# A change to a kernel

A Trainium2 kernel in raw Bass. Each change is traced through the code before it is run; then its result is given, and at the end why.

## The inputs

From the reference program:

~~~python
D_MODEL = 1024
BATCH = 1
SEQ = 256
DEPTH = 2
GRID_W = 64
CTX_LEN = 256
N_MIXERS = 4
EPS = 1e-6
ROPE_THETA = 10000.0
Q_BLOCK = 128
FNET_GROUPS = 8
FNET_GROUP_DIM = D_MODEL // FNET_GROUPS
DIFF_HEAD_DIM = 64
DIFF_HEADS = D_MODEL // (2 * DIFF_HEAD_DIM)
HGRN_EXPAND = 128
HGRN_HEADS = D_MODEL // HGRN_EXPAND
HGRN_HEAD_V = D_MODEL // HGRN_HEADS
HGRN_FORGET_DIM = HGRN_HEADS * HGRN_EXPAND
HGRN_CHUNK = 64
GQA_HEAD_DIM = 128
GQA_Q_HEADS = D_MODEL // GQA_HEAD_DIM
GQA_KV_HEADS = 2
GQA_GROUP = GQA_Q_HEADS // GQA_KV_HEADS
D_FF = -(-8 * D_MODEL // (3 * 256)) * 256
N_FNET_LAYERS = len(range(0, DEPTH, N_MIXERS))
N_DIFF_LAYERS = len(range(1, DEPTH, N_MIXERS))
N_HGRN_LAYERS = len(range(2, DEPTH, N_MIXERS))
N_GQA_LAYERS = len(range(3, DEPTH, N_MIXERS))
DEPTH_2 = 1
D_MIX = D_MODEL
D_LRU = D_MIX // 2
LRU_HEADS = 8
LRU_HEAD_DIM = D_LRU // LRU_HEADS
CONV_WIDTH = 4
LRU_C = 8.0
D_GLA = D_MIX - D_LRU
GLA_HEADS = 4
GLA_DV = D_GLA // GLA_HEADS
TOP_K = 2
def setup_inputs(seed=0):
    out = dict(first_inputs(seed))
    for name, value in second_inputs(seed + 1).items():
        if name != "x":
            out[name + "_2"] = value
    return out
def setup_inputs(seed=0):
    import zlib
    import numpy as np
    out = dict(_drawn_inputs(seed))
    spreads = {}
    factors = {'diff_q_gain': 3.458,
     'diff_k_gain': 4.78,
     'lru_br_2': 18.485,
     'lru_bi_2': 3.961,
     'gla_ba_2': 8.0,
     'b_coarse_2': 8.0,
     'b_fine_2': 8.0,
     'diff_subln_gain': 2.671}
    for name, (base, spread) in spreads.items():
        noise = np.random.default_rng([zlib.crc32(name.encode()), seed]).standard_normal(out[name].shape)
        drawn = base * np.exp(spread * noise) if base else spread * noise
        out[name] = __import__('jax').numpy.asarray(drawn.astype(out[name].dtype))
    for name, factor in factors.items():
        out[name] = (out[name] * factor).astype(out[name].dtype)
    return out
~~~

## The kernel

This version passes the check below. Parts that the changes do not touch are left out, as marked.

~~~python
import math
from contextlib import ExitStack
import numpy as np
import concourse.bass as bass
from concourse import mybir
F32 = mybir.dt.float32
F32R = mybir.dt.float32r
I32 = mybir.dt.int32
U32 = mybir.dt.uint32
ALU = mybir.AluOpType
ACT = mybir.ActivationFunctionType
AX = mybir.AxisListType.X
P = 128
D = 1024
KC = 8
# ... lines 16 to 19 left out
NE = 32
NP = NE // 2
EPS = 1e-6
LAM_INIT = 0.8 - 0.6 * math.exp(-0.3 * 1)
BW = 2048
# ... lines 25 to 73 left out
STREAM = [("ada", 0, 0, k) for k in range(6)]
FRONT = {0: [(0, 6), (0, 7)] + [(1, k) for k in range(5)], 1: [(1, k) for k in range(5, 8)], 2: [(2, k) for k in range(5)], 3: [(2, k) for k in range(5, 8)]}
_first = BLK["fin", 0, 0]
for _m, _t in enumerate(SPLIT):
    STREAM.append(_t)
    if 1 <= _m - _first <= 24:
        STREAM.append(("ada", 1) + divmod(_m - _first - 1, 8))
    if _t[0] == "fnet":
        STREAM += [("ada", 0, s, k) for s, k in FRONT.get(_t[1], ())]
    for _after, _s, _ks in ((("din", DIN[1]), 0, range(3)), (("din", DIN[2]), 0, (3,)), (("din", DIN[3]), 0, (4,)), (("din", DIN[4]), 0, (5,)),
# ... lines 84 to 86 left out
        if _t == _after:
            STREAM += [("ada", 2, _s, k) for k in _ks]
NPRE = len(STREAM)
MOE = []
for _p in range(NP + 1):
    if _p < NP:
# ... lines 93 to 95 left out
STREAM += MOE
PLACE = {t: n for n, t in enumerate(STREAM)}
NBLK = len(STREAM)
# ... lines 99 to 105 left out
class Signal:
    def __init__(self, sem, events):
        self.sem, self.value, self.count, self.total = sem, {}, 0, len(events)
# ... lines 109 to 111 left out
    def at(self, *name):
        return self.sem, self.value[name]
    def up(self, *name):
        self.count += 1
        assert self.value[name] == self.count, name
        return self.sem, 1
    def end(self):
        return self.sem, self.total
class Chain:
    def __init__(self, sem):
        self.sem, self.count = sem, 0
    def up(self):
        self.count += 1
        return self.sem, 1
    def now(self):
        return self.sem, self.count
def program(nc, wblk, cols_d, cons_d, small_d, wa2_d, xin_d, xnat_d, dft_d, rope_d, out_d):
    ctx = ExitStack()
    with ctx:
        def sb(name, shape, dt=F32):
            return ctx.enter_context(nc.sbuf_tensor(name, shape, dt))
        def sem(name):
            return ctx.enter_context(nc.semaphore(name))
        def signal(name, events):
            return Signal(sem(name), events)
# ... lines 137 to 199 left out
        hM = sb("hTm", [P, KC, L])
# ... lines 201 to 235 left out
            return rope[:, RAT[name][0]:RAT[name][1]]
        def modcol(layer, s, chunk6, c):
            o = s * 48 + chunk6 * 8 + c
            return mod[:, layer, o:o + 1]
        eps = lcol[:, 60:61]
        ident, ones = con("ident"), con("ones")
        LAT, CX = (0, L), (L, L2)
        NORM_N = (L2, L2, L2, L, L, L, L)
        NORM_SQ = (None, chunks(FHID[0]), part(att, 0, KC, L2), part(att, 2048, KC, L), narrow(FHID[1]), sq5, xg[:, 0, :, :])
        NORM_STREAMS = ((LAT, CX), (LAT, CX), (LAT, CX), (LAT,), (LAT,), (LAT,), (LAT,))
        NORM_MOD = ((0, 0), (0, 3), (1, 0), (1, 3), (2, 0), (2, 3), None)
        NORM_GAIN = (("ng", 0), ("ng", 8), ("ng", 16), ("ng", 24), ("gmix", 0), ("gffn", 0), ("gfin", 0))
        NORM_A = {}
        for r in range(6):
            for s in range(len(NORM_STREAMS[r])):
                o = 8 * len(NORM_A)
                NORM_A[r, s] = amod[:, o:o + 8]
        NORM_A[6, 0] = col("gfin", 0, 8)
# ... lines 254 to 259 stand in the diff
        s_tile = [sem(f"tile{t}_landed") for t in range(4)]
        FILL = [14, 7, 8, 9, 10, 11, 12, 13] + [(NPRE + i) % RING for i in range(RING)] + [4, 5, 6]
        slots, landings, uses = {}, {}, {}
        for n in range(NBLK):
            i = n - NPRE
            slot = n % RING if i < 0 else FILL[i % RING2]
            uses[slot] = uses.get(slot, 0) + 1
            slots[n], landings[n] = slot, uses[slot]
        def landed(tag):
            n = PLACE[tag]
            return s_ring[slots[n]], 16 * landings[n]
        def block_of(tag):
            slot = slots[PLACE[tag]]
            if slot == 14:
                return small[:, NSM - 1024:NSM + 1024]
            return ring[:, slot, :] if slot < RING else ring2[:, slot - RING, :] if slot < 13 else flat(tmp)
        s_hi = signal("weights_high", [(m, h) for m in range(len(SPLIT)) for h in range(4)])
        s_lov = signal("weights_low_dve", [(m, h) for m in range(len(SPLIT)) for h in dve_quarters(m)])
        s_log = signal("weights_low_pool", [(m, h) for m in range(len(SPLIT)) for h in pool_quarters(m)])
        def quarter(m, h):
            n = width(SPLIT[m]) // 4
            r = slice(h * n, (h + 1) * n)
            return block_of(SPLIT[m])[:, r], whi[:, m % 2, r], wlo[:, m % 2, r]
        events = []
        for m, t in enumerate(SPLIT):
            if t[0] in ("fnet", "fin"):
                mine = [[t + (0,)], [t + (1,)]]
            elif t[0] == "fout":
                kn = 4 if t[3] < 5 else 2
                mine = [[t[:3] + (4 * t[3] + kk,)] for kk in range(kn)]
# ... lines 290 to 293 left out
            elif t[0] == "din":
                mine = [[t + (0,)], [t + (1,)]]
            else:
                mine = [[t]]
            mine[-1].append(("done", m))
            events += mine
        s_wmm = signal("weight_products", events)
        s_cond = signal("conditions_ready", [("c0",), ("c2",)])
        s_zero = signal("cleared", [("cact",), ("eps",), ("pick",), ("lx",), ("sT",)])
        events = []
        for n, (layer, s) in enumerate(SETS):
            mine = [[("sum", n)]] if layer == 1 else [[(n, k)] for k in range(8)]
            mine[-1].append(("rows", n))
            events += mine
        s_adam = signal("ada_products", events)
        s_adv = signal("ada_weighted", [(n, k) for n in (3, 4, 5) for k in range(8)])
        s_arow = signal("ada_rows", [(n,) for n in range(9)])
        s_adat = signal("ada_columns", [(n,) for n in range(9)])
# ... lines 312 to 319 stand in the diff
        s_ny = signal("normed", triples)
        s_nh = signal("normed_high", [t for t in triples if t[0] < 6])
        s_nl = signal("normed_low", [t for t in triples if 1 <= t[0] < 5])
        s_xsum = signal("token_squares", [(t,) for t in range(4)])
        s_xroot = signal("token_roots", [(0,)])
        s_fs = signal("token_waves_scaled", [(t,) for t in range(4)])
        s_a0 = signal("fnet_scales", [(0,)])
        s_d1 = signal("dft_tokens", [(c,) for c in range(KC)])
        s_za = signal("spectrum_scaled_act", [(c,) for c in range(0, KC, 2)])
        s_zv = signal("spectrum_scaled_dve", [(c,) for c in range(1, KC, 2)])
        s_dc = signal("spectrum_shifted", [(c,) for c in range(KC)])
        s_d2 = signal("dft_channels", [(c,) for c in range(KC)])
        s_d2q = signal("dft_sines_kept", [(c,) for c in range(KC)])
        s_d2s = signal("dft_joined", [(c,) for c in range(KC)])
        s_d2h = signal("dft_high", [(c,) for c in range(KC)])
        s_d2l = signal("dft_low", [(c,) for c in range(KC)])
        s_fna = signal("fnet_out", [(c,) for c in range(KC)])
        s_fnx = signal("fnet_added", [(c, s) for c in range(KC) for s in range(2)])
# ... lines 338 to 377 left out
                                    ("in", 3), ("in", 8), ("oh", 0), ("oh", 1), ("oh", 2), ("oh", 3), ("lh", 0), ("lh", 1), ("lh", 2), ("lh", 3),
                                    ("groot",), ("in", 9), ("mh", 0), ("mh", 1)])
        s_xv = signal("mixer_dve", [("wll",), ("lam",), ("glr",), ("rate",), ("z",), ("gs",), ("cv", 0), ("cv", 1), ("gq",), ("gk",), ("gb",), ("cv", 2), ("cv", 3),
                                    ("gv", 0), ("qd",), ("kd",), ("gv", 1), ("la",), ("st", 0), ("st", 1), ("st", 2), ("u0",), ("u",)]
                      + [("sc", t2, h) for t2 in range(2) for h in range(4)] + [("scan", c) for c in range(4)] + [("ll", c) for c in range(4)]
                      + [("gdiag",), ("gm", 0), ("ml", 0), ("gm", 1), ("ml", 1)])
        s_xg = signal("mixer_pool", [("ke",), ("gx",)] + [("y", c) for c in range(4)] + [("osq", 0), ("osq", 1)])
        s_mxx = signal("mixer_added", [(c,) for c in range(KC)])
        TURN = ((0, 0), (1, 0), (0, 1), (1, 1))
        s_a5 = signal("router_gains", [("gain",), ("rows",), ("const",), ("rstd",)])
        s_cr = signal("router_constant", [("cr",)])
        s_z = signal("tokens_scaled", [(c,) for c in range(KC)])
        s_lg = signal("router_logits", [("lg",)])
        s_htr = signal("tokens_turned", TURN)
        s_hth = signal("tokens_high", TURN)
        s_htl = signal("tokens_low", TURN)
        s_gexp = signal("group_exp", [(t2,) for t2 in range(2)])
        s_texp = signal("top_exp", [(t2,) for t2 in range(2)])
# ... lines 396 to 402 stand in the diff
        r_spp = signal("r_spread", [(p,) for p in range(NP)])
        r_sc = signal("r_scattered", [(p, half) for p in range(NP) for half in range(2)])
        r_sel = signal("r_selected", [(q,) for q in range(8)])
        r_gxv = signal("r_gathered_dve", [(q, j) for q in range(8) for j in (0, 2)])
        r_gxa = signal("r_gathered_act", [(q, j) for q in range(8) for j in (1, 3)])
        r_sil = signal("r_gates", [(p,) for p in range(NP)])
        r_hid = signal("r_hidden", [(p,) for p in range(NP)])
        r_hidT = signal("r_hidden_turned", [(p,) for p in range(NP)])
        r_gw = signal("r_weights", [(p,) for p in range(NP)])
        r_sw = signal("r_weights_turned", [(p,) for p in range(NP)])
        r_gs = signal("r_slot_weights", [(p,) for p in range(NP)])
        r_oh = signal("r_out_high", [(p, half) for p in range(NP) for half in range(2)])
        r_ol = signal("r_out_low", [(p, half) for p in range(NP) for half in range(2)])
        d_dg = signal("d_diagonals", [("dg",)])
        d_bc = signal("d_factors", [("bc",)])
        d_hy = signal("d_normed", [(c,) for c in range(KC)])
        d_hm = signal("d_shifted", [(c,) for c in range(KC)])
        d_ct = signal("d_weights_pe", [(0,), (1,)])
# ... lines 421 to 526 left out
        def expert_block(tag):
            return block_of(tag).rearrange("p (k c) -> p k c", k=4)
# ... lines 529 to 534 left out
        def sync(e):
# ... lines 536 to 541 left out
            def room(i):
                if FILL[i] == 14:
                    e.wait_ge(*s_xp.at("wi", 1))
                    e.wait_ge(*s_adat.at(8))
                elif FILL[i] < RING:
                    used(STREAM[NPRE - RING + i - 8])
                elif i == 1:
                    e.wait_ge(*s_xp.end())
                    e.wait_ge(*s_xa.end())
                    e.wait_ge(*s_xv.end())
                    e.wait_ge(*s_xg.end())
                elif FILL[i] == 4:
                    e.wait_ge(*s_mxx.end())
                    e.wait_ge(*s_htr.end())
            for t in range(4):
                e.dma_start(xnat[:, t, :], xnat_d[:, t, :]).then_inc(s_tile[t], 16)
            for n, tag in enumerate(STREAM):
                i = n - NPRE
                if i >= RING2:
                    e.wait_ge(*s_rel.at(*STREAM[n - RING2]))
                elif i >= 0:
                    room(i)
# ... lines 564 to 586 stand in the diff
                t = e.matmul(bank[SUM_BANK[r]][:, 0:n], ones, NORM_SQ[r][:, c, 0:n], start=c == 0, stop=c == KC - 1)
            if cs[-1] == KC - 1:
                t.then_inc(*s_sum.up(r))
        def pe(e):
            def warm(n, b):
                constants_only(e, n, b)
            def ada_rows(n, ks):
                layer, s = SETS[n]
                for k in ks:
                    tag = ("ada", layer, s, k)
                    w = block_of(tag)
                    e.wait_ge(*landed(tag))
                    if k == 0 and n:
                        e.wait_ge(*s_arow.at(n - 1))
                        if n == 1:
                            e.wait_ge(*s_mod.at(0, 1))
                    for g in range(4):
                        t = e.matmul(bank[7][32 * g:32 * g + 32, :], cact[:, 1 if layer == 2 else 0, k, :], w[:, g * 512:(g + 1) * 512],
# ... lines 605 to 622 left out
            def router(cs):
                for c in cs:
                    e.wait_ge(*s_sqv.at(5, c))
# ... lines 626 to 713 left out
            def ffn(layer, around, after_chunk, after_block):
                n = FN[layer]
                H, hsp = FH[layer], FHSP[layer]
                last = len(NORM_STREAMS[2 * layer + 1]) - 1
# ... lines 718 to 722 left out
                for what, k in FIRST_PAIRS:
                    if first[what] is None:
                        first[what] = parts(("fin", layer, what), KC)
                    if what == 0:
                        e.wait_ge(*s_nl.at(2 * layer + 1, k, last))
# ... lines 728 to 751 left out
                for half in range(2):
                    for kb in range(6):
                        kn = 4 if kb < 5 else 2
                        ws = parts(("fout", layer, half, kb), kn)
                        for kk in range(kn):
                            k = 4 * kb + kk
                            e.wait_ge(*s_hpl.at(layer, half, k))
                            hp = [hsp[:, k % NSP[layer], x, 0:n] for x in range(2)]
                            for q in (2, 3, 0, 1) if k == 0 and half == 0 else range(4):
# ... lines 761 to 769 left out
                                t = mm3(bank[(4 * half + q) % 6][:, 0:n], [w[:, kk, q * P:(q + 1) * P] for w in ws], hp, k == 0, k == FC - 1)
# ... lines 771 to 823 left out
            def scores(j):
# ... lines 825 to 830 left out
                for c in range(2):
                    pr = slice(64 * c, 64 * c + 64)
# ... lines 833 to 993 left out
            def states():
# ... lines 995 to 997 left out
                for n in range(3):
                    half = slice(64 * (n % 2), 64 * (n % 2) + 64)
# ... lines 1000 to 1004 left out
            def chunk_scores():
# ... lines 1006 to 1008 left out
                for t2 in range(2):
                    for h in range(4):
                        m, hh = h // 2, h % 2
                        pr = slice(64 * hh, 64 * hh + 64)
# ... lines 1013 to 1017 left out
            def heads(m):
                for hh in range(2):
                    h = 2 * m + hh
                    pr = slice(64 * hh, 64 * hh + 64)
# ... lines 1022 to 1131 left out
            with e.Else():
                s_sum.count -= 1
                pe_dense(e)
                pe_sums(e, 6)
        def gather(e, q, j):
            e.wait_ge(*r_sel.at(q))
            if q == 0:
                e.wait_ge(*(s_htl.at(1, 0) if j < 2 else s_htl.end()))
            elif j % 2:
                e.wait_ge(*r_hidT.at(2 * (q - 1) + j // 2))
            else:
                e.wait_ge(*r_sw.at(2 * (q - 1) + j // 2))
            for i in range(2):
                c = 4 * (j // 2) + 2 * i + j % 2
                for n in range(4):
                    t = e.matmul(gather_bank(q, j)[:, i * 256:(i + 1) * 256], h2[n % 2][:, n // 2, c * P:(c + 1) * P], Gs[:, q % 2, n // 2, :],
                                 start=n == 0, stop=n == 3)
            t.then_inc(*r_gxp.up(q, j))
        def pe_routed(e):
# ... lines 1151 to 1159 stand in the diff
                            t.then_inc(*s_rel.up(*tags[i]))
            def gate_up(p):
                q, o = p // 2, 128 * (p % 2)
                lhs = lambda k, i: xg[:, q % 2, k, o + 64 * i:o + 64 * i + 64]
                if 1 <= p < 15:
                    e.wait_ge(*r_gxa.at((p + 1) // 2, 1 if p % 2 else 3))
                else:
                    e.wait_ge(*(r_hidT.at(14) if p else r_gxa.at(0, 1)))
                if p == 0:
                    e.wait_ge(*r_gxv.at(0, 0))
                side_by_side(bank[4], p, "eg", 0, 0, lhs, True, False)
                if p % 2 == 0:
                    e.wait_ge(*r_gxv.at(q, 2))
                if p == 0:
                    e.wait_ge(*r_gxa.at(0, 3))
                side_by_side(bank[4], p, "eg", 1, 4, lhs, False, True)
                if 1 <= p < 15:
                    e.wait_ge(*r_gxv.at((p + 1) // 2, 0 if p % 2 else 2))
# ... lines 1178 to 1185 left out
                t.then_inc(*r_trp.up(p))
            def spread(p):
                e.wait_ge(*r_gw.at(p))
                for t2 in range(2):
                    t = e.transpose(bank[5][:, t2 * P:(t2 + 1) * P], Gw[:, p % 2, t2, :], ident)
                t.then_inc(*r_spp.up(p))
            def down(p):
                lhs = lambda k, i: hidT[:, p % 2, k, 64 * i:64 * i + 64]
                e.wait_ge(*r_hidT.at(p))
                for half in range(2):
                    if p:
                        e.wait_ge(*r_ol.at(p - 1, half))
                    side_by_side(bank[6 + half], p, "ed", half, 0, lhs, True, True)
            def scatter(p, half):
                e.wait_ge(*r_sw.at(p))
                for part_ in range(2):
                    e.wait_ge(*(r_ol if part_ else r_oh).at(p, half))
                    for c in range(4 * half, 4 * half + 4):
# ... lines 1204 to 1211 stand in the diff
                    gate_up(p)
                if p >= 2:
                    for half in range(2):
                        scatter(p - 2, half)
                if p < NP:
                    turn_h(p)
                    spread(p)
                if 1 <= p <= NP:
                    down(p - 1)
# ... lines 1221 to 1230 stand in the diff
            e.matmul(bank[7][:, 0:L], ones, rst[:, 0, 0:L], start=True, stop=True).then_inc(*d_bc.up("bc"))
            e.wait_ge(*d_hm.end())
            for t2 in range(2):
                e.transpose(bank[4][0:NE, t2 * P:(t2 + 1) * P], comb[:, t2, :], ident).then_inc(*d_ct.up(t2))
            def all_tokens(p, name):
                for kh in range(2):
                    for i in range(2):
                        tag = (name, 2 * p + i, kh)
                        w = expert_block(tag)
                        e.wait_ge(*landed(tag))
                        for kk in range(4):
                            for f in range(4):
                                if kh == 0 and kk == 0:
                                    x = 2 * p + i
                                    if name == "eg":
                                        e.wait_ge(*d_wbc.at(2 * p + 1))
                                        if p:
                                            e.wait_ge(*d_hid.at(x - 2, f | 1))
                                    else:
                                        e.wait_ge(*d_sil.at(x, f | 1))
                                t = e.matmul(bank[4 + 2 * i + f // 2][:, (f % 2) * L:(f % 2 + 1) * L], w[:, kk, f * P:(f + 1) * P],
                                             hM[:, 4 * kh + kk, 0:L], start=kh == 0 and kk == 0 and f % 2 == 0, stop=kh == 1 and kk == 3,
                                             skip_group_check=True)
                        t.then_inc(*s_rel.up(*tag))
            def up(p):
                for i in range(2):
                    x = 2 * p + i
                    e.wait_ge(*d_selv.at(x))
                    e.wait_ge(*d_cta.at("comb"))
                    if p:
                        e.wait_ge(*d_hid.at(2 * p - 2, 3))
                    e.matmul(bank[4 + i][:, 0:L], selb[0:NE, :], combT[0:NE, :], start=True, stop=True).then_inc(*d_selp.up(x))
                all_tokens(p, "eg")
                all_tokens(p, "eu")
            def down(p):
                for half in range(2):
                    for i in range(2):
# ... lines 1268 to 1274 stand in the diff
                                    e.wait_ge(*d_hw.at(x, k))
                                t = e.matmul(acc(4 * half + q), w[:, k, q * P:(q + 1) * P], hide[:, p % 2, i, k, :],
                                             start=p == 0 and i == 0 and q % 2 == 0 and k == 0, stop=p == NP - 1 and i == 1 and k == 3,
                                             skip_group_check=True)
                        t.then_inc(*s_rel.up(*tag))
            for p in range(NP + 1):
                if p < NP:
# ... lines 1282 to 1288 stand in the diff
                while at[0] < min(upto, 4 * len(SPLIT)):
                    m, h = divmod(at[0], 4)
                    at[0] += 1
                    w, hi, _ = quarter(m, h)
                    if h == 0:
                        e.wait_ge(*landed(SPLIT[m]))
                        if m >= 2:
                            e.wait_ge(*s_wmm.at("done", m - 2))
                    e.activation(hi, w, ACT.Copy).then_inc(*s_hi.up(m, h))
            def arow_of(i):
                e.wait_ge(*s_adam.at("rows", i))
                if i:
                    e.wait_ge(*s_adat.at(i - 1))
                e.activation(arow[:, :], bank[7][:, :], ACT.Copy).then_inc(*s_arow.up(i))
            def square(r, c, ready):
                n = NORM_N[r]
                ready(c)
                e.activation(NORM_SQ[r][:, c, 0:n], xT[:, c, 0:n], ACT.Square).then_inc(*s_sqa.up(r, c))
            def squares(r, ready, cs):
                for c in cs:
                    square(r, c, ready)
# ... lines 1310 to 1313 left out
            def high(r):
                layer, chunk6 = NORM_MOD[r]
                dst = NORM_DST[r] if r == 5 else NORM_DST[r][0]
                for c in range(KC):
                    for s, (a, b) in enumerate(NORM_STREAMS[r]):
                        if c == 0:
                            e.wait_ge(*modulated(layer, s, chunk6))
                        e.wait_ge(*s_ny.at(r, c, s))
# ... lines 1322 to 1333 left out
            e.wait_ge(*s_xsum.end())
# ... lines 1335 to 1360 left out
            for c in range(KC):
# ... lines 1362 to 1371 left out
                if c >= 4:
                    for a in {4: (0,), 5: (2,), 6: (), 7: (4, 6)}[c]:
                        square(1, a, lambda a: e.wait_ge(*s_fnx.at(a, 1)))
            def ffn(layer, ready, after_norm, after_fin, after_block):
# ... lines 1376 to 1388 left out
                if layer:
                    squares(3, ready, (6,))
# ... lines 1391 to 1407 left out
                for half in range(2):
                    pairs_done = 0 if half else nsp
                    for kb in range(6):
                        kn = 4 if kb < 5 else 2
                        m = BLK["fout", layer, half, kb]
                        for kk in range(kn):
                            while pairs_done < min(FC, 4 * kb + kk + nsp):
                                high_pair(half, pairs_done)
                                pairs_done += 1
                            split(4 * (m + 1) + (kk + 1) * (4 // kn))
                        after_block(6 * half + kb)
            def early2(j):
# ... lines 1420 to 1422 left out
                if j in (8, 9):
                    a = 2 * (j - 8)
                    e.wait_ge(*s_hpl.at(0, 1, a))
                    square(2, a, lambda c: e.wait_ge(*s_fx.at(0, c, 1)))
# ... lines 1427 to 1430 left out
            squares(2, lambda c: e.wait_ge(*s_fx.at(0, c, 1)), (4, 6))
# ... lines 1432 to 1507 left out
            for b in range(4):
                split(4 * (BLK["dout", b] + 2))
                if b:
                    square(3, 2 * b - 2, lambda c: e.wait_ge(*s_ax.at(c)))
            def early4(j):
                if j in (8, 9):
# ... lines 1514 to 1516 left out
                    square(4, a, lambda c: e.wait_ge(*s_fx.at(1, c, 0)))
# ... lines 1518 to 1533 left out
            squares(4, lambda c: e.wait_ge(*s_fx.at(1, c, 0)), (4, 6))
# ... lines 1535 to 1599 left out
            e.wait_ge(*s_sum.at(5))
            e.activation(rstd, bank[5][:, 128:144].rearrange("p (t x) -> p x t", x=8)[:, 0, :], ACT.Sqrt, bias=eps, scale=1.0 / D).then_inc(*s_root.up(5))
            e.wait_ge(*s_a5.at("rstd"))
            for t2, q in TURN:
                e.wait_ge(*s_htr.at(t2, q))
                src, r = bank[TURN_BANK[t2, q]][:, :], slice(q * 512, (q + 1) * 512)
                e.activation(h2[0][:, t2, r], src, ACT.Copy, scale=rstd[:, t2:t2 + 1]).then_inc(*s_hth.up(t2, q))
            for t2 in range(2):
                o = 128 * t2
                e.wait_ge(*s_rv.at("m1", t2))
                e.activation(tiny[:, o + 48:o + 52], tiny[:, o:o + 4], ACT.Exp, bias=tiny[:, o + 38:o + 39],
                             accum_out=tiny[:, o + 52:o + 53]).then_inc(*s_gexp.up(t2))
            for t2 in range(2):
                o = 128 * t2
                e.wait_ge(*s_rv.at("d", t2))
                e.activation(tiny[:, o + 93:o + 94], tiny[:, o + 92:o + 93], ACT.Exp).then_inc(*s_texp.up(t2))
            act_gathered(e, 0, 1)
            act_gathered(e, 0, 3)
# ... lines 1618 to 1630 stand in the diff
        def act_gathered(e, q, j):
            e.wait_ge(*r_gxp.at(q, j))
            for i, dst, src, shift in gathered_chunks(q, j):
                t = e.activation(dst, src, ACT.Identity, bias=shift)
            t.then_inc(*r_gxa.up(q, j))
        def act_routed(e):
            for p in range(NP + 1):
                q = p // 2
                if p < NP:
                    e.wait_ge(*s_rel.at("eg", 2 * p + 1, 1))
                    if p:
                        e.wait_ge(*r_hid.at(p - 1))
                    e.activation(sgb, bank[4][:, :], ACT.Silu).then_inc(*r_sil.up(p))
                    e.wait_ge(*r_trp.at(p))
                    if p >= 2:
                        e.wait_ge(*s_rel.at("ed", 2 * p - 3, 1))
                    e.activation(hidT[:, p % 2, :, :], bank[4][:, :].rearrange("p (k n) -> p k n", k=4), ACT.Copy).then_inc(*r_hidT.up(p))
                if 1 <= p <= NP:
                    e.wait_ge(*r_gs.at(p - 1))
                    for half in range(2):
                        e.wait_ge(*s_rel.at("ed", 2 * p - 1, half))
                        if p >= 2:
                            e.wait_ge(*r_sc.at(p - 2, half))
# ... lines 1654 to 1657 left out
        def act_dense(e):
            for c in range(KC):
                e.wait_ge(*d_hy.at(c))
                e.activation(hM[:, c, :], hM[:, c, :], ACT.Identity, bias=modcol(2, 0, 3, c)).then_inc(*d_hm.up(c))
            e.wait_ge(*d_ct.at(1))
            e.activation(combT[0:NE, :], bank[4][0:NE, 0:L], ACT.Copy).then_inc(*d_cta.up("comb"))
            for p in range(NP):
# ... lines 1665 to 1670 left out
                for i in range(2):
                    x = 2 * p + i
                    e.wait_ge(*s_rel.at("eg", 2 * p + 1, 1))
# ... lines 1674 to 1677 left out
        def pool(e):
# ... lines 1679 to 1736 left out
            e.wait_ge(*s_ny.at(4, KC - 1, 0))
# ... lines 1738 to 1761 left out
        own_v = Chain(sem("dve_own"))
# ... lines 1763 to 1779 left out
        def dve(e):
# ... lines 1781 to 1797 left out
            def weigh(p, s):
                n, k = 3 + p // 8, p % 8
                tag = ("ada", 1, p // 8, k)
                w, c = block_of(tag), cact[:, 0, k, s:s + 1]
                if s == 0:
                    e.wait_ge(*landed(tag))
# ... lines 1804 to 1813 left out
            def square(r, c, ready):
                n = NORM_N[r]
                ready(c)
                e.tensor_tensor(NORM_SQ[r][:, c, 0:n], xT[:, c, 0:n], xT[:, c, 0:n], ALU.mult).then_inc(*s_sqv.up(r, c))
            def squares(r, ready, cs):
                for c in cs:
                    square(r, c, ready)
# ... lines 1821 to 1831 left out
            def normed(r):
# ... lines 1833 to 1844 left out
                for c in range(KC):
                    for s, (a, b) in enumerate(NORM_STREAMS[r]):
                        y = (hM if r == 6 else NORM_SQ[r])[:, c, a:b]
                        e.scalar_tensor_tensor(y, xT[:, c, a:b], NORM_A[r, s][:, c:c + 1], rst[:, 0, a:b], ALU.mult, ALU.mult).then_inc(*s_ny.up(r, c, s))
# ... lines 1849 to 1902 left out
            for c in range(KC):
# ... lines 1904 to 1906 left out
                for s in range(2):
                    r = slice(s * L, (s + 1) * L)
                    e.scalar_tensor_tensor(xT[:, c, r], tmp[:, c % 4, r], modcol(0, s, 2, c), xT[:, c, r], ALU.mult, ALU.add).then_inc(*s_fnx.up(c, s))
                if c % 2:
                    square(1, c, lambda c: e.wait_ge(*s_fnx.at(c, 1)))
            mods(2)
            def ffn(layer, ready, after_fin, after_k):
# ... lines 1914 to 1936 left out
                for half in range(2):
                    pairs_done = 2 if half else nsp
                    for kb in range(6):
                        kn = 4 if kb < 5 else 2
                        m = BLK["fout", layer, half, kb]
                        for kk in range(kn):
                            while pairs_done < min(FC, 4 * kb + kk + nsp):
                                low_pair(half, pairs_done)
                                pairs_done += 1
                            split(4 * (m + 1) + (kk + 1) * (4 // kn))
                            after_k(6 * half + kb, kk)
                        if kb == 5:
                            for q in range(4):
# ... lines 1950 to 1953 left out
                                for s in range(ns):
                                    r = slice(s * L, (s + 1) * L)
# ... lines 1956 to 1961 left out
            def ada_fout(j, kk):
                if j < 2 and kk % 2:
                    weigh(22 + j, kk // 2)
                if (j, kk) == (5, 0):
                    mods(5)
                if j in (8, 9) and kk == 3:
                    square(2, 2 * j - 15, lambda c: e.wait_ge(*s_fx.at(0, c, 1)))
# ... lines 1969 to 1971 left out
            squares(2, lambda c: e.wait_ge(*s_fx.at(0, c, 1)), (5, 7))
# ... lines 1973 to 2034 left out
            def sum_values(i):
                r = slice(8 * i, 8 * i + 8)
# ... lines 2037 to 2040 left out
            def scale_values(i):
                r = slice(8 * i, 8 * i + 8)
# ... lines 2043 to 2081 left out
            for b in range(4):
# ... lines 2083 to 2086 left out
                square(3, 2 * b + 1, lambda c: e.wait_ge(*s_ax.at(c)))
            def early4(j, kk):
                if j in (8, 9) and kk == 3:
                    square(4, 2 * j - 15, lambda c: e.wait_ge(*s_fx.at(1, c, 0)))
# ... lines 2091 to 2116 left out
            squares(4, lambda c: e.wait_ge(*s_fx.at(1, c, 0)), (5, 7))
# ... lines 2118 to 2152 left out
            for m in range(8):
                o = slice(m * 64, (m + 1) * 64)
# ... lines 2155 to 2172 left out
            for n in range(3):
# ... lines 2174 to 2176 left out
                for m in range(2):
                    for hh in range(2):
                        pr = slice(64 * hh, 64 * hh + 64)
# ... lines 2180 to 2223 left out
            def low_heads(pr):
                o2 = slice(4 + 2 * pr, 6 + 2 * pr)
# ... lines 2226 to 2242 left out
            for b in range(4):
# ... lines 2244 to 2249 left out
                for m in range(2):
                    square(5, 2 * b + m, lambda c: e.wait_ge(*s_mxx.at(c)))
# ... lines 2252 to 2258 left out
            def tokens_low(q):
                for t2 in range(2):
                    r = slice(q * 512, (q + 1) * 512)
# ... lines 2262 to 2297 left out
            e.wait_ge(*s_htr.end())
# ... lines 2299 to 2305 left out
            own(e.tensor_reduce(lcol[:, 61:62], bank[5][:, 64:96], AX, ALU.max))
            e.wait_ge(*s_rv.at("rkm"))
            dve_select(e, 0)
            tokens_low(1)
            e.tensor_scalar(lcol[:, 62:63], lcol[:, 61:62], float(SLOTS), None, ALU.is_gt).then_inc(*own_v.up())
            e.wait_ge(*own_v.now())
            e.tensor_copy(flag[:, :], lcol[:, 62:63]).then_inc(*s_rv.up("flag"))
            dve_gathered(e, 0, 0)
            dve_gathered(e, 0, 2)
            e.wait_ge(*s_texp.at(1))
            e.wait_ge(*s_gexp.at(1))
            own(e.tensor_scalar(cols_of(94), cols_of(93), 1.0, None, ALU.add))
            own(e.tensor_tensor(cols_of(94), cols_of(94), cols_of(52), ALU.mult))
            for t in range(2):
                own(e.reciprocal(col_of(t, 95), col_of(t, 94)))
            own(e.tensor_tensor(cols_of(96), cols_of(95), cols_of(93), ALU.mult))
            own(e.tensor_tensor(cols_of(100, 8), cols_of(74, 8), wide(95, 8), ALU.mult))
            own(e.tensor_tensor(cols_of(116, 8), cols_of(84, 8), wide(96, 8), ALU.mult))
            own(e.tensor_tensor(cols_of(100, 8), cols_of(100, 8), cols_of(116, 8), ALU.add))
# ... lines 2325 to 2347 stand in the diff
            for t2 in range(2):
                for i in range(4):
                    t = e.tensor_scalar(Gs[:, q % 2, t2, 64 * i:64 * i + 64], slot_row, rkm[:, t2, 4 * q + i:4 * q + i + 1], None, ALU.is_equal)
            t.then_inc(*r_sel.up(q))
        def dve_gathered(e, q, j):
            e.wait_ge(*r_gxp.at(q, j))
            for i, dst, src, shift in gathered_chunks(q, j):
                t = e.tensor_scalar(dst, src, shift, None, ALU.add)
            t.then_inc(*r_gxv.up(q, j))
        def dve_routed(e):
            def slot_weights(p):
                if p >= 2:
                    e.wait_ge(*r_spp.at(p - 2))
                for t2 in range(2):
                    for i in range(2):
                        x = 2 * p + i
                        t = e.tensor_scalar(Gw[:, p % 2, t2, 64 * i:64 * i + 64], slot_row, rkm[:, t2, x:x + 1], comb[:, t2, x:x + 1],
                                            ALU.is_equal, ALU.mult)
                t.then_inc(*r_gw.up(p))
            slot_weights(0)
            for p in range(NP + 1):
                q = p // 2
                if p < NP:
# ... lines 2371 to 2373 left out
                    e.wait_ge(*s_rel.at("eu", 2 * p + 1, 1))
# ... lines 2375 to 2378 left out
                    if p >= 2:
                        e.wait_ge(*r_sc.at(p - 2, 1))
# ... lines 2381 to 2383 left out
                if p >= 1:
                    e.wait_ge(*r_gs.at(p - 1))
                    for half in range(2):
                        r = slice(half * 512, (half + 1) * 512)
                        e.wait_ge(*r_oh.at(p - 1, half))
                        if p >= 2:
                            e.wait_ge(*r_sc.at(p - 2, half))
# ... lines 2391 to 2394 left out
                if p + 1 < NP:
                    slot_weights(p + 1)
        def dve_dense(e):
# ... lines 2398 to 2401 left out
            for c in range(KC):
                e.scalar_tensor_tensor(hM[:, c, :], xT[:, c, 0:L], A5[:, c:c + 1], bank[7][:, 0:L], ALU.mult, ALU.mult).then_inc(*d_hy.up(c))
            def select(x):
                e.tensor_copy(selb[0:NE, :], ident[0:NE, x:x + 1].to_broadcast([NE, P])).then_inc(*d_selv.up(x))
            for p in range(NP):
# ... lines 2407 to 2411 left out
                for i in range(2):
                    x = 2 * p + i
                    e.wait_ge(*s_rel.at("eu", 2 * p + 1, 1))
                    if p >= 2:
                        e.wait_ge(*s_rel.at("ed", 2 * p - 3, 1))
# ... lines 2417 to 2467 left out
def kernel(**inputs):
# ... lines 2469 to 2472 left out
    shapes = {"wblk": (NBLK, P, BW), "cols": (P, NCOL), "cons": (P, NCON), "small": (P, NSM), "wa2": (16, 256),
# ... lines 2474 to 2476 left out
    program(nc, ap["wblk"], ap["cols"], ap["cons"], ap["small"], ap["wa2"], ap["xin"], ap["xnat"], ap["dft"], ap["rope"], out)
# ... lines 2478 to 2482 left out
    wblk = np.zeros((NBLK, P, BW), np.float32)
    for n, t in enumerate(STREAM):
        if t[0] == "ada":
            m = w["w_ada_2"][0] if t[1] == 2 else w["w_ada"][t[1]]
            wblk[n] = m[t[3] * P:(t[3] + 1) * P, t[2] * BW:(t[2] + 1) * BW]
        elif t[0] == "fin":
            b = t[2] // 2 + (t[2] % 2) * (DFF // 256)
            wblk[n] = colblock(w["ffn_w_in"][t[1]], b)
        elif t[0] == "fout":
            kn = 4 if t[3] < 5 else 2
            wblk[n, :, :kn * 512] = rowblock(w["ffn_w_out"][t[1]], t[3], kn, t[2])
        elif t[0] == "eg":
            wblk[n] = rowblock(w["w_gate_2"][0, t[1]], t[2], 4, 0)
        elif t[0] == "eu":
            wblk[n] = rowblock(w["w_up_2"][0, t[1]], t[2], 4, 0)
        elif t[0] == "ed":
            wblk[n] = rowblock(w["w_down_2"][0, t[1]], 0, 4, t[2])
        else:
            name = {"fnet": "fnet_w_out", "din": "diff_w_in", "dout": "diff_w_out", "win": "w_in_2", "wout": "w_out_2"}[t[0]]
            wblk[n] = colblock(w[name][0], t[1])
# ... lines 2503 to 2540 left out
    for name, src in (("wr", "lru_wr_2"), ("wi", "lru_wi_2")):
        a = np.zeros((P, 4, P), np.float32)
        for h in range(8):
            r = slice(64 * (h % 2), 64 * (h % 2) + 64)
# ... lines 2545 to 2550 left out
    arrays = {"in_wblk": wblk, "in_cols": cols, "in_cons": cons, "in_dft": dft, "in_rope": rope, "in_small": small,
# ... lines 2552 to 2555 left out
~~~

## The check

Each version is built for the chip and then run in the instruction-level simulator with its race detector on. The run must end, and the outputs must be finite and agree with the reference within bounds. A version can fail by a data race, a semaphore race, a deadlock, NaN or inf, wrong values, a read of memory that it has not written, or a refusal by the build. The simulator fills memory that was never written with NaN and refuses most reads of bytes that still belong to an earlier tile.

## Change 1, to the kernel above

~~~diff
--- before.py
+++ after.py
@@ -254,6 +254,7 @@
         NORM_DST = (None, FH[0], AH, FH[1], XH, hM, hM)
         SUM_BANK = (None, 5, 3, 5, 3, 5, 4)
         s_ring = [sem(f"ring{i}_landed") for i in range(RING2)]
+        s_last = [sem(f"last_blocks{kk}_landed") for kk in range(4)]
         s_cols, s_cons, s_x = sem("cols_landed"), sem("cons_landed"), sem("x_landed")
         s_dft, s_small, s_wa2, s_out = sem("dft_landed"), sem("small_landed"), sem("wa2_landed"), sem("out_stored")
         s_rope_in = sem("rope_landed")
@@ -312,8 +313,8 @@
         s_mod = signal("modulation", [(n, s) for n in range(9) for s in range(1 if n >= 6 else 2)])
         def modulated(layer, s, chunk6):
             return s_mod.at(3 * layer + chunk6 // 2, s)
-        s_sqa = signal("squares_act", [(r, c) for r in range(1, 5) for c in range(0, KC, 2)] + [(6, c) for c in range(KC)])
-        s_sqv = signal("squares_dve", [(r, c) for r in range(1, 5) for c in range(1, KC, 2)] + [(5, c) for c in range(KC)])
+        s_sqa = signal("squares_act", [(r, c) for r in range(1, 5) for c in range(0, KC, 2)] + [(6, c) for c in range(KC - 1)])
+        s_sqv = signal("squares_dve", [(r, c) for r in range(1, 5) for c in range(1, KC, 2)] + [(5, c) for c in range(KC)] + [(6, KC - 1)])
         s_sum = signal("sums", [(r,) for r in range(1, 7)])
         s_root = signal("roots", [(r,) for r in range(1, 7)])
         triples = [(r, c, s) for r in (1, 2, 3, 4, 6) for c in range(KC) for s in range(len(NORM_STREAMS[r]))]
@@ -396,7 +397,7 @@
         s_rv = signal("routing_dve", [[(name, 0), (name, 1)] for name in ("m1", "asg", "d")] + [("rkm",), ("flag",), [("comb", 0), ("comb", 1)]])
         s_rank = signal("ranks", [("rank",)])
         s_rel = signal("experts_used", MOE)
-        s_done = signal("experts_done", [(0,), (1,)])
+        s_done = signal("experts_done", [("all",)])
         s_fin = signal("final_added", [(c,) for c in range(KC)])
         r_gxp = signal("r_gathered", [(q, j) for q in range(8) for j in (1, 0, 3, 2)])
         r_trp = signal("r_turned", [(p,) for p in range(NP)])
@@ -564,23 +565,28 @@
                 elif n >= RING:
                     used(STREAM[n - RING])
                 w = width(tag)
-                e.dma_start(block_of(tag)[:, 0:w], wblk[n, :, 0:w]).then_inc(landed(tag)[0], 16)
+                if n < NBLK - 2:
+                    e.dma_start(block_of(tag)[:, 0:w], wblk[n, :, 0:w]).then_inc(landed(tag)[0], 16)
+            for kk in range(4):
+                r = slice(512 * kk, 512 * kk + 512)
+                for n in (NBLK - 2, NBLK - 1):
+                    e.dma_start(block_of(STREAM[n])[:, r], wblk[n, :, r]).then_inc(s_last[kk], 16)
                 if n == 17:
                     e.dma_start(xT[:, :, :], xin_d).then_inc(s_x, 16)
                 if n == 30:
                     e.dma_start(small[:, 0:NSM], small_d).then_inc(s_small, 16)
                     e.dma_start(wa2[:, :], wa2_d).then_inc(s_wa2, 16)
-            for c in (0, 4):
-                e.wait_ge(*s_ny.at(6, c + 3, 0))
-                e.dma_start(out_d[:, c:c + 4, :], hM[:, c:c + 4, :]).then_inc(s_out, 16)
-            e.wait_ge(s_out, 32)
+            for c, n in ((0, 4), (4, 2), (6, 2)):
+                e.wait_ge(*s_ny.at(6, c + n - 1, 0))
+                e.dma_start(out_d[:, c:c + n, :], hM[:, c:c + n, :]).then_inc(s_out, 16)
+            e.wait_ge(s_out, 48)
         def constants_only(e, n, b):
             for _ in range(n):
                 e.matmul(bank[b][:, :], ones, cons[:, 0:512], start=True, stop=True)
         def pe_sums(e, r, cs=range(KC)):
             n = NORM_N[r]
             for c in cs:
-                if c % 2 and r < 6:
+                if (c % 2 if r < 6 else c == KC - 1):
                     e.wait_ge(*s_sqv.at(r, c))
                 else:
                     e.wait_ge(*s_sqa.at(r, c))
@@ -1151,9 +1157,13 @@
             def side_by_side(out, p, name, half, kcs, lhs, start, stop):
                 tags = [(name, 2 * p + i, half) for i in range(2)]
                 ws = [expert_block(tag) for tag in tags]
-                e.wait_ge(*landed(tags[0]))
-                e.wait_ge(*landed(tags[1]))
+                last = PLACE[tags[1]] == NBLK - 1
+                if not last:
+                    e.wait_ge(*landed(tags[0]))
+                    e.wait_ge(*landed(tags[1]))
                 for kk in range(4):
+                    if last:
+                        e.wait_ge(s_last[kk], 32)
                     for i in range(2):
                         t = e.matmul(out[64 * i:64 * i + 64, :], lhs(kcs + kk, i), ws[i][:, kk, :], start=start and kk == 0, stop=stop and kk == 3)
                         if kk == 3:
@@ -1204,8 +1214,6 @@
                         t = e.matmul(acc(c), osp[:, part_, c * P:(c + 1) * P], Sw[:, p % 2, :], start=p == 0 and part_ == 0 and c % 2 == 0,
                                      stop=p == NP - 1 and part_ == 1, skip_group_check=True)
                 t.then_inc(*r_sc.up(p, half))
-                if p == NP - 1:
-                    e.wait_ge(*r_sc.at(p, half)).then_inc(*s_done.up(half))
             for p in range(NP + 2):
                 q = p // 2
                 if p < NP:
@@ -1221,10 +1229,9 @@
                 if q < 7:
                     gather(e, q + 1, 2 * (p % 2) + 1)
                     gather(e, q + 1, 2 * (p % 2))
-            constants_only(e, 3, 5)
             pe_sums(e, 6)
         def pe_dense(e):
-            s_rel.count = s_done.count = 0
+            s_rel.count = 0
             e.wait_ge(*r_gxa.at(0, 3))
             e.wait_ge(*r_gxv.at(0, 2))
             e.wait_ge(*d_dg.at("dg"))
@@ -1268,7 +1275,10 @@
                         x = 2 * p + i
                         tag = ("ed", x, half)
                         w = expert_block(tag)
-                        e.wait_ge(*landed(tag))
+                        if PLACE[tag] < NBLK - 2:
+                            e.wait_ge(*landed(tag))
+                        for kk in range(4 if PLACE[tag] >= NBLK - 2 else 0):
+                            e.wait_ge(s_last[kk], 32)
                         for q in range(4):
                             for k in range(4):
                                 if q == 0 and half == 0:
@@ -1282,7 +1292,7 @@
                     up(p)
                 if p >= 1:
                     down(p - 1)
-            e.wait_ge(*s_rel.end()).then_inc(s_done.sem, 2)
+            e.wait_ge(*s_rel.end()).then_inc(*s_done.up("all"))
         def act(e):
             at = [0]
             def split(upto):
@@ -1618,13 +1628,13 @@
             e.wait_ge(*s_rv.at("flag"))
             over = e.value_load(flag[0:1, 0:1], min_val=0, max_val=1)
             def last_norm():
-                squares(6, lambda c: e.wait_ge(*s_fin.at(c)), range(KC))
+                squares(6, lambda c: e.wait_ge(*s_fin.at(c)), range(KC - 1))
                 root(6)
             with e.If(over == 0):
                 act_routed(e)
                 last_norm()
             with e.Else():
-                s_sqa.count -= KC
+                s_sqa.count -= KC - 1
                 s_root.count -= 1
                 act_dense(e)
                 last_norm()
@@ -2325,23 +2335,25 @@
             e.tensor_tensor(grouped(comb), in_group(100), by_group(44), ALU.mult).then_inc(*s_rv.up("comb", 0))
             e.wait_ge(*s_rv.at("comb", 1))
             over = e.value_load(flag[0:1, 0:1], min_val=0, max_val=1)
-            def last_norm():
+            def last_norm(ready):
                 for c in range(KC):
                     if c % 4 == 0:
-                        e.wait_ge(*s_done.at(c // 4))
+                        ready(c // 4)
                     added_last(c)
+                square(6, KC - 1, lambda c: e.wait_ge(*s_fin.at(c)))
                 normed(6)
             def added_last(c):
                 e.scalar_tensor_tensor(xT[:, c, 0:L], acc(c), modcol(2, 0, 5, c), xT[:, c, 0:L], ALU.mult, ALU.add).then_inc(*s_fin.up(c))
             with e.If(over == 0):
                 dve_routed(e)
-                last_norm()
+                last_norm(lambda half: e.wait_ge(*r_sc.at(NP - 1, half)))
             with e.Else():
                 s_fin.count -= KC
                 s_ny.count -= KC
+                s_sqv.count -= 1
                 own_v.count -= 1
                 dve_dense(e)
-                last_norm()
+                last_norm(lambda half: e.wait_ge(*s_done.at("all")))
         def dve_select(e, q):
             if q >= 2:
                 e.wait_ge(*r_gxp.at(q - 2, 2))
~~~

### Trace

1. Hunks in order.
 - Four semaphores `s_last[0..3]` are added.
 - `s_sqa` loses event (6,7) and `s_sqv` gains it.
 - `s_done` shrinks to one event, "all".
 - The sync loop guards the block load with `n < NBLK - 2`, then a new `for kk in range(4)` loads quarters of the last two blocks. The lines after it, `if n == 17` and `if n == 30` (xT, small, wa2), keep their indentation.
 - The output goes out in three stores with a wait of 48.
 - `pe_sums` takes square (6,7) from `s_sqv`.
 - `side_by_side` waits on `s_last[kk]` for the last pair.
 - The `s_done` increments in `scatter` and three warm matmuls are gone.
 - The dense `down` waits on `s_last`, and `s_done.up("all")` ends the dense path.
 - ACT squares seven chunks. DVE squares chunk 7, and `last_norm` takes a `ready` argument.

2. `s_last` arithmetic. For each kk two DMAs run, each adding 16, so 32 is the sum of both full counts. The wait is `e.wait_ge(s_last[kk], 32)`. Could it pass with one quarter still missing? The Trainium skill, DMA page, says only the full 16 per DMA means landed. 32 is the full total of the only two DMAs on that semaphore, so no other increment can fill it. Each of the four semaphores has one generation, so this count holds.

3. Slot reuse for the last two blocks. The loop body still executes `e.wait_ge(*s_rel.at(*STREAM[n - RING2]))` for n = NBLK-2 and NBLK-1, since only the `dma_start` is guarded. Both waits therefore precede the quarter loads on the sync queue. The slot was free before, and it is free now.

4. The squares. ACT: `squares(6, ..., range(KC - 1))` gives seven `up(6, c)` calls, matching the seven events, and the Else branch subtracts `KC - 1`. DVE: `square(6, KC - 1, ...)` increments (6,7), the last event in the `s_sqv` list, after (5,0..7). The Else branch subtracts 1. In `pe_sums(e, 6)`, c = 0..6 waits on `s_sqa` and c = 7 on `s_sqv`. The DVE square reads xT chunk 7 after `s_fin.at(7)`, a wait on its own engine's completed write. It writes `xg[:, 0, 7, 0:L]`. Is something still reading xg there? On the routed path DVE has waited `r_sc.at(15, 1)`, and `gate_up(15)` precedes it in PE order. On the dense path `s_done` follows `s_rel.end()`. This closes.

5. Accumulator readers. Routed: `ready(c // 4)` is `r_sc.at(NP - 1, half)`, incremented by the final matmul of that half itself (`t.then_inc(*r_sc.up(p, half))`). PE matmuls complete in program order, so the earlier sums of that half are complete too. Dense: a single event "all" at value 1 follows `s_rel.end()`, and both halves wait on it. The removed routed increments of `s_done` leave it at zero there, and no printed routed wait on `s_done` remains.

6. Output: waits at chunks 3, 5 and 7, and stores of 4, 2 and 2 chunks, cover 0..7. 3 × 16 = 48. These agree.

7. Now the nesting of the sync loop. Before the change, the body of `for n, tag in enumerate(STREAM)` at 16 spaces held the block DMA, then `if n == 17:` and `if n == 30:`. After it, `for kk in range(4):` stands at 12 spaces, which ends the `enumerate` loop. Its body at 16 spaces is `r = slice(...)`, `for n in (NBLK - 2, NBLK - 1):` with its DMA at 20, and then the two unchanged ifs at 16. Do those ifs still see n = 17 and n = 30?

8. By hand. For the stream trips n = 0, 17, 30, ..., NBLK-1, each trip does its waits and, for n < NBLK-2, the block DMA, with nothing after it. At n = 17 no xT load is issued. Then kk = 0: the inner loop leaves n = NBLK-1, so `if n == 17` tests NBLK-1. MOE alone holds eg, eu and ed blocks for 32 experts, two halves each, which is 192 entries, so NBLK-1 is at least 191. The test is false, and so is `n == 30`. kk = 1, 2, 3 give the same. So `e.dma_start(xT[:, :, :], xin_d).then_inc(s_x, 16)` and the loads of small and wa2 are never emitted in the program.

9. Consequence. `s_x`, `s_small` and `s_wa2` receive no increment in any printed line. Who waits on them? The waiting lines are left out. xT is read by DVE in `e.scalar_tensor_tensor(xT[:, c, r], tmp[:, c % 4, r], modcol(0, s, 2, c), xT[:, c, r], ...)`. `s_x` exists only to order such a reader after the DMA, and the version before passed the race detector, which requires an order between that DMA and its first reader. That wait asks for 16 on a semaphore that stays at 0, so DVE stops there. `s_fnx` never rises, ACT and PE wait, and sync, at `used(...)` for a later block, waits for releases. All of them stop.

10. Could a read of unfilled xT come first? Only if no wait on `s_x` precedes it, which would have been a race in the passing version. A wait reached first stalls rather than reading NaN. The first token squares come from `xnat`, which has its own `s_tile` loads, so the front part runs normally up to the stall.

11. Weighing. The new semaphores, the counts and the tail handoff all hold. The displaced ifs drop three input loads on every schedule. The forecast is a hang at the wait for `x_landed`, with the engines waiting for ever. A read of never-written xT would be the alternative only if that wait were missing.

Verdict before the run: it deadlocks (chance of passing: 2 in 100).

### Result

The version deadlocked.

~~~text
DeadlockException: Deadlock detected!
simulate(): machine quiescent with 17 timeline(s) still parked — deadlock:
  core 0 I-3271: parked on SemWait { wait: SyncWait { sync_type: semaphore, id: 121, ant_name: Some("x_landed"), wait_mode: sem_ge_imm, wait_value: Some(16), wait_reg: None }, receive_overhead_ns: 11 }
  core 0 I-6419: parked on SemWait { wait: SyncWait { sync_type: semaphore, id: 131, ant_name: Some("weights_high"), wait_mode: sem_ge_imm, wait_value: Some(10), wait_reg: None }, receive_overhead_ns: 35 }
  core 0 I-6972: parked on SemWait { wait: SyncWait { sync_type: semaphore, id: 132, ant_name: Some("weights_low_dve"), wait_mode: sem_ge_imm, wait_value: Some(6), wait_reg: None }, receive_overhead_ns: 12 }
[cut]
~~~

## Trying a fix

Steps 7 to 9 found it. I-3271 is parked on `x_landed` for 16, the `s_x` increment that is never emitted. The waits on `weights_high` for 10 and `weights_low_dve` for 6 are likely downstream. The message is cut, so most of the 17 timelines are not shown.

~~~diff
--- before.py
+++ after.py
@@ -568,8 +568,4 @@
                 if n < NBLK - 2:
                     e.dma_start(block_of(tag)[:, 0:w], wblk[n, :, 0:w]).then_inc(landed(tag)[0], 16)
-            for kk in range(4):
-                r = slice(512 * kk, 512 * kk + 512)
-                for n in (NBLK - 2, NBLK - 1):
-                    e.dma_start(block_of(STREAM[n])[:, r], wblk[n, :, r]).then_inc(s_last[kk], 16)
                 if n == 17:
                     e.dma_start(xT[:, :, :], xin_d).then_inc(s_x, 16)
@@ -577,4 +573,8 @@
                     e.dma_start(small[:, 0:NSM], small_d).then_inc(s_small, 16)
                     e.dma_start(wa2[:, :], wa2_d).then_inc(s_wa2, 16)
+            for kk in range(4):
+                r = slice(512 * kk, 512 * kk + 512)
+                for n in (NBLK - 2, NBLK - 1):
+                    e.dma_start(block_of(STREAM[n])[:, r], wblk[n, :, r]).then_inc(s_last[kk], 16)
             for c, n in ((0, 4), (4, 2), (6, 2)):
                 e.wait_ge(*s_ny.at(6, c + n - 1, 0))
~~~

Both ifs return to the `enumerate` body, so `s_x`, `s_small` and `s_wa2` each get their increment at n = 17 or 30. The quarter loads follow the whole loop, after both release waits, and each `s_last[kk]` still totals 32. No space or count is added. The risk is a fault in the tail that the hang hid: the order of the last pair in `MOE`, or the chunk 7 square in `xg`. The printed lines support both. Chance of passing: 90 in 100.

The patched version passed the check.

The run confirms the moved lines: the simulator run now ends with outputs in bounds (the patched version was not run on a chip). The patch cures the fault, adds no wait and gives up no part of the change. "The printed lines support both" is too much: the lines that build `MOE` are left out, so the order of the last pair was a guess, which the passing run bears out. That the two weight waits were downstream was also a guess.

## Why change 1 failed

A line of Python that emits an instruction does so only when its own test holds while the program is built, and the indentation decides in which loop that test is made. The rule comes from the code: the one printed increment of `s_x` stands under `if n == 17:`. Before the change that test lay inside `for n, tag in enumerate(STREAM)`, where n takes the value 17. A chip would hang too (not run), since the instruction stream would hold no DMA that raises the semaphore.

The trace in hindsight. The forecast was right. Steps 7 and 8 decided it, and they hold: the indentation, then the value of n in each of the four trips.

Step 9 placed the stopped wait on DVE and sketched the chain through `s_fnx`. The waiting lines are left out, so that was a guess. The result confirms the semaphore and the count but not the engine. Step 10 argued from the race detector that a wait comes before any read of xT, and the result agrees: the run stalled and reported no such read.

No second fault showed. The patched version keeps the `s_last` waits, the square moved to DVE and the three stores, which steps 2 to 6 had accepted, and it passed.

To carry over. When a new loop is inserted before existing conditional lines in a Python-built kernel, check which loop now owns those lines and what value the reused loop variable holds there. Then confirm that every input load is still emitted and its semaphore still raised.
